# A change to a kernel

A Trainium2 kernel in Tile. Each change is traced through the code before it is run; then its result is given, and at the end why.

## The inputs

From the reference program:

~~~python
D_MODEL = 1024
BATCH = 1
SEQ = 128
DEPTH = 2
DEC_BATCH = 1
DEC_SEQ = 512
PAST_LEN = 128
GRID_W = 64
HEAD_DIM = 64
N_HEADS_NA = 8
N_HEADS_RWKV = 8
N_HEADS_DIFF = 8
D_NA = N_HEADS_NA * HEAD_DIM
D_RWKV = N_HEADS_RWKV * HEAD_DIM
D_DIFF = N_HEADS_DIFF * 2 * HEAD_DIM
NA_KH = 8
NA_KW = 16
DECAY_LORA = 64
ICL_LORA = 64
GATE_LORA = 128
P_RWKV = 3 * D_RWKV + DECAY_LORA + ICL_LORA + GATE_LORA
P_EVEN = 3 * D_NA + P_RWKV
RWKV_SPLITS = (D_RWKV, 2 * D_RWKV, 3 * D_RWKV, 3 * D_RWKV + DECAY_LORA, 3 * D_RWKV + DECAY_LORA + ICL_LORA)
D_FF = -(-(8 * D_MODEL) // (3 * 256)) * 256
N_EVEN = (DEPTH + 1) // 2
N_ODD = DEPTH // 2
Q_BLOCK = 128
ROPE_F = HEAD_DIM // 4
ROPE_BASE = 10000.0
NORM_EPS = 1e-6
GN_EPS = 64e-5
kernel_name = "hybrid_diffusion_na_rwkv7_diffattn_step"
~~~

The reference program's inputs, by name, type and shape:

~~~text
x_prompt: float32 [1, 128, 1024]
x_sample: float32 [1, 512, 1024]
c: float32 [1, 1024]
cache_na_k: float32 [1, 1, 128, 8, 64]
cache_na_v: float32 [1, 1, 128, 8, 64]
state_rwkv: float32 [1, 1, 2, 8, 64, 64]
cache_diff_k: float32 [1, 1, 128, 8, 128]
cache_diff_v: float32 [1, 1, 128, 8, 128]
c_ctx: float32 [1024]
w_ada: float32 [2, 1024, 6144]
b_ada: float32 [2, 6144]
norm_mix: float32 [2, 1024]
norm_ffn: float32 [2, 1024]
norm_final: float32 [1024]
w_in_even: float32 [1, 1024, 3328]
w_out_even: float32 [1, 1024, 1024]
na_rpb: float32 [1, 8, 15, 31]
rw_mu: float32 [1, 2, 1792]
rw_w0: float32 [1, 2, 512]
rw_w2: float32 [1, 2, 64, 512]
rw_a0: float32 [1, 2, 512]
rw_a2: float32 [1, 2, 64, 512]
rw_kk: float32 [1, 512]
rw_ka: float32 [1, 512]
rw_bonus: float32 [1, 2, 8, 64]
rw_g2: float32 [1, 128, 512]
rw_lnw: float32 [1, 512]
rw_lnb: float32 [1, 512]
w_qkv_diff: float32 [1, 1024, 3072]
w_out_diff: float32 [1, 1024, 1024]
diff_lam_q: float32 [1, 2, 64]
diff_lam_k: float32 [1, 2, 64]
diff_subln: float32 [1, 128]
ffn_w1: float32 [2, 1024, 2816]
ffn_w3: float32 [2, 1024, 2816]
ffn_w2: float32 [2, 2816, 1024]
~~~

## The kernel

This version passes the check below. Parts that the changes do not touch are left out, as marked.

~~~python
import math
from contextlib import ExitStack
import numpy as np
import concourse.bass as bass
import concourse.tile as tile
from concourse import mybir
from concourse._compat import with_exitstack
F32 = mybir.dt.float32
F32R = mybir.dt.float32r
I32 = mybir.dt.int32
AF = mybir.ActivationFunctionType
ALU = mybir.AluOpType
AX = mybir.AxisListType
PSUM = bass.MemoryType.PSUM
P = 128
D = 1024
KT = D // P
TS = 512
TP = 128
T = TS + TP
HT = T // 2
GW = 64
NFF = 22
# ... lines 24 to 29 stand in the diff
NEG = -1.0e30
NORM_EPS = 1e-6
GN_EPS = 64e-5
LAM_INIT = 0.8 - 0.6 * math.exp(-0.3 * 1)
CDEC = math.exp(-0.5)
RPW = 64
NA_TILES = ((0, 2), (0, 3), (1, 3), (2, 2))
NA_KIND = (0, 1, 1, 2)
NA_COFF = (16, 0, 0, 0)
NA_MW = (256, 384, 256)
# ... lines 40 to 42 left out
for _n, _w in (("norm", 40), ("bada", 96), ("mu", 28), ("w0", 8), ("a0", 8), ("kk", 4), ("ka", 4),
               ("lnw", 4), ("lnb", 4), ("bon", 8), ("c", 16), ("sub", 1)):
    SMALL[_n] = (_o, _w)
    _o += _w
# ... lines 47 to 53 stand in the diff
NCONST = _o
NKEEP = CONST["ind8"][0]
def bc(ap, pos, n):
    l = [list(x) for x in ap.ap]
    l.insert(pos, [0, n])
    return bass.AP(ap.tensor, ap.offset, l)
@with_exitstack
def tile_backbone(ctx: ExitStack, tc: tile.TileContext, I, O, stop=99):
    nc = tc.nc
    V, A, G, PE, SY = nc.vector, nc.scalar, nc.gpsimd, nc.tensor, nc.sync
    const = ctx.enter_context(tc.tile_pool(name="const", bufs=1))
    SM = ctx.enter_context(tc.tile_pool(name="SM", bufs=4))
    uid = [0]
    def nm(s):
        uid[0] += 1
        return f"{s}{uid[0]}"
    cur = {"lo": V}
    def unit(shape, dt=F32, name="u"):
        return cur["u"].tile(shape, dt, tag="u", name=nm(name))
    def tmp(shape, dt=F32, name="t", pool=None):
        return (pool or cur["t"]).tile(shape, dt, tag="t", name=nm(name))
# ... lines 75 to 84 left out
    def cv(n):
        o, w = CONST[n]
        return cst[:, o:o + w] if o < NKEEP else cur["cst"][:, o - NKEEP:o - NKEEP + w]
    ident, e0, gm = cv("ident"), cv("e0"), cv("gm")
# ... lines 89 to 92 left out
    def ps1(pool, name="ps"):
        return pool.tile([P, 512], F32, tag="ps", name=nm(name))
    def ps2(pool, name="pp"):
        return pool.tile([P, 2, 512], F32, tag="pp", name=nm(name))
    def pair(pool, name="pr"):
        return [ps1(pool, name), ps1(pool, name)]
    def hv(ap, h):
        return ap[:, HT * h:HT * h + HT]
    cs = const.tile([P, KT, 32], F32, name="cs")
    G.memset(cs, 0.0)
    A.activation(cs[:, :, 0:2], sv("c").rearrange("p (k s) -> p k s", s=2), AF.Silu)
# ... lines 104 to 117 stand in the diff
        pt = ps1(pool, "pt")
        for j in range(4):
            PE.transpose(pt[:, 128 * j:128 * j + 128], sb[:, 128 * j:128 * j + 128], ident)
        V.tensor_reduce(out=ada[l][:, 4 * n:4 * n + 4, :],
                        in_=pt.rearrange("p (j g m) -> p j m g", j=4, g=4)[:, :, 0:2, :], axis=AX.X, op=ALU.add)
        b = sv("bada")[:, 48 * l + 4 * n:48 * l + 4 * n + 4]
        V.tensor_tensor(ada[l][:, 4 * n:4 * n + 4, :], ada[l][:, 4 * n:4 * n + 4, :], bc(b, 2, 2), ALU.add)
    def ada_gain(l, which):
        i = 2 * l + which
# ... lines 127 to 146 stand in the diff
        hh, hl = [], []
        for u in range(KT // 2):
            a = unit([P, 2, T], F32R, "hh")
            b = unit([P, 2, T], F32R, "hl")
# ... lines 151 to 165 left out
    fill = [None]
    class later:
        def __enter__(self):
            if fill[0] is not None:
                self.at = tc.cur_priority
                tc.cur_priority = fill[0]
        def __exit__(self, *a):
            if fill[0] is not None:
                fill[0] = tc.cur_priority
                tc.cur_priority = self.at
    def load_w(src, kn, cols):
        at = tc.cur_priority
        tc.cur_priority = max(0, at - AHEAD[0])
        raw = cur["wr"].tile([P, kn * cols], F32, tag="wr", name=nm("wr"))
        n = kn * cols
        SY.dma_start(raw[:, 0:n], src)
        wh = cur["ws"].tile([P, kn * cols], F32R, tag="wh", name=nm("wh"))
        wl = cur["ws"].tile([P, kn * cols], F32R, tag="wl", name=nm("wl"))
        A.copy(wh[:, 0:n], raw[:, 0:n])
        cur["lo"].tensor_tensor(wl[:, 0:n], raw[:, 0:n], wh[:, 0:n], ALU.subtract)
        tc.cur_priority = at
        return (wh[:, 0:n].rearrange("p (k c) -> p k c", k=kn), wl[:, 0:n].rearrange("p (k c) -> p k c", k=kn))
# ... lines 188 to 190 left out
        pr = cur["p"].tile([P, 2, 512], F32, tag=tag, name=nm("pp"))
# ... lines 192 to 198 left out
    def proj(ws, hh, hl, pp, halves=(0, 1)):
# ... lines 200 to 208 left out
    def resid(xk, pp, gate, m, halves=(0, 1), nx=None):
# ... lines 210 to 283 left out
        acc = tmp([P, T], name="acc")
# ... lines 285 to 293 left out
        pss = ps2(pp, "pss")
# ... lines 295 to 297 left out
        r4 = rsqrt4(pss[:, 0, 0:160], NORM_EPS, 1.0 / D)
        pr = ps2(pp, "pr")
# ... lines 300 to 302 left out
    def ffn(l, hh, hl, xs, nx):
        gate = ada[l][:, 40:48, :]
        with tc.tile_pool(name=f"xf{l}", bufs=6, reuse_waits="tile") as X:
# ... lines 306 to 330 left out
            for m in range(KT - LAST):
                down(m, (0, 1))
            for h in range(2):
                for m in range(KT - LAST, KT):
# ... lines 335 to 342 stand in the diff
    def lpool(st, name, bufs, **kw):
        return st.enter_context(tc.tile_pool(name=name, bufs=bufs, reuse_waits="tile", **kw))
    def prio(n):
        tc.cur_priority = n
    with tc.tile_pool(name="c0", bufs=1) as c0:
        rst = ExitStack()
        UA = rpool(rst, "UA", 8)
        cur["u"] = UA
        with ExitStack() as st:
            pp = lpool(st, "ppi", 2, space=PSUM)
# ... lines 353 to 362 stand in the diff
            dbg("d_h", hh[3].bitcast(F32))
# ... lines 364 to 371 stand in the diff
        V.tensor_scalar(muc, muc, -1.0, 1.0, op0=ALU.mult, op1=ALU.add)
        w0h = c0.tile([P, 8], F32, name="w0h")
# ... lines 374 to 383 left out
        G.memset(zt, 1.0)
        G.memset(zt.rearrange("p (c t) -> p c t", t=64)[:, :, 0], 0.0)
        lora = c0.tile([P, T], F32, name="lora")
        glo = c0.tile([P, T], F32, name="glo")
# ... lines 388 to 399 stand in the diff
            ps = ps1(pp, "pj")
            k = 0
# ... lines 402 to 409 stand in the diff
            ws = halves(I["w_in_u"][ti])
            u = tmp([P, T], name="us")
            uv = u[:, 0:TS].rearrange("p (r c) -> p c r", r=8)
            ps = half_proj(ws, 0)
            A.copy(uv[:, 0:40, :], ps[:, 0:HT].rearrange("p (c r) -> p c r", r=8))
            yield 3.2
# ... lines 416 to 451 stand in the diff
            V.tensor_scalar(glo, glo, 0.5, 0.5, op0=ALU.mult, op1=ALU.add)
        def qk_proj(which, p):
            t = tmp([P, T], name="qk")
            ws = halves(I["w_in_qk"][4 * which + p])
            for h in range(2):
# ... lines 457 to 484 stand in the diff
            for _ in gen:
# ... lines 486 to 493 stand in the diff
        for h in range(8):
# ... lines 495 to 498 left out
                         bass.AP(w.tensor, w.offset + 7 * 48, [[720, 16], [-48, 8], [1, 384]]))
# ... lines 500 to 505 stand in the diff
        def rev(ap):
# ... lines 507 to 510 left out
        BXB = 3
# ... lines 512 to 515 left out
        St = [[c0.tile([P, 2, P], F32, name=nm("S")) for _ in range(2)] for _ in range(2)]
        for g in range(2):
            for j in range(2):
# ... lines 519 to 530 stand in the diff
            for d in range(2):
# ... lines 532 to 536 left out
                th = tmp([P, T], name="th", pool=TE)
# ... lines 538 to 540 left out
                pa = pair(qe, "pa")
# ... lines 542 to 544 left out
                at = tmp([P, T], name="at", pool=TE)
                for h in range(2):
                    A.activation(hv(at, h if d == 0 else 1 - h), fl(pa[h][:, 0:HT]), AF.Tanh, scale=0.5,
                                 bias=a0h[:, 4 * d + p:4 * d + p + 1])
# ... lines 549 to 558 stand in the diff
                V.tensor_scalar(kt, at, sv("ka")[:, p:p + 1], kac[:, p:p + 1], op0=ALU.mult, op1=ALU.add)
                V.tensor_tensor(kt, kt, fl(kTp), ALU.mult)
                bon = sv("bon")[:, 4 * d + p:4 * d + p + 1]
                if d == 0:
                    V.tensor_scalar_mul(bs, kt, bon)
                else:
# ... lines 565 to 571 stand in the diff
                else:
                    kk3, r3 = (bass.AP(x.tensor, x[:, :].offset + T - 1, [list(x[:, :].ap[0]), [-64, NCH], [-1, 64]])
                               for x in (kkp, rTp))
                V.tensor_tensor(BX[d][:, :, d, :], c64(at), PI3, ALU.mult)
                V.tensor_tensor(BX[d][:, :, 1 - d, :], c64(kt), PI3, ALU.mult)
# ... lines 577 to 585 stand in the diff
                        pscr = ps1(qe, "psc")
                        for j in range(n):
                            PE.matmul(pscr[:, 128 * j:128 * j + 128], lhsT=BX[d][HS[h], c + j],
                                      rhs=KR[d][HS[h], c + j], start=True, stop=True)
                        pv = pscr[:, 0:128 * n].rearrange("p (c t) -> p c t", t=128)
                        V.tensor_tensor(Am[d][:, h, c:c + n, :], pv[:, :, 0:64], bc(mk[:, 0:64], 1, n), ALU.mult)
                        V.tensor_tensor(Bm[d][:, h, c:c + n, :], pv[:, :, 64:128], bc(mk[:, 64:128], 1, n), ALU.mult)
                for q in range(2):
# ... lines 594 to 609 stand in the diff
            ai, mi = (x.rearrange("p c a t -> p (c a t)")[0:nb, 0:1024] for x in (ai_, mi_))
            SY.dma_start(mi, I["eye"][0:nb, :])
# ... lines 612 to 614 left out
            for j in range(31):
# ... lines 616 to 619 left out
                V.tensor_tensor(t3, bc(ai[:, rows, jj], 2, w), bc(mi[:, jj, cols], 1, jj), ALU.mult)
# ... lines 621 to 632 stand in the diff
                uvd = UV[d].rearrange("p (b e) f -> p b e f", e=2)
                for b0 in (0, 4):
                    pv = ps1(qe, "pvt")
# ... lines 636 to 641 left out
            AXV = role("BX", [P, NCH, P], BXB)
            for i0 in range(0, NCH, 4):
                n = min(4, NCH - i0)
                px = ps1(qe, "pax")
                for d in range(2):
                    for j in range(n):
                        for h in range(2):
                            c = chunk(d, i0 + j)
                            PE.matmul(px[OWN[d], 128 * j + 64 * h:128 * j + 64 * h + 64], lhsT=Am[d][OTH[d], h, c, :],
                                      rhs=UV[d][OTH[d], c, HS[h]], start=True, stop=True, skip_group_check=True)
                A.copy(AXV[:, i0:i0 + n].rearrange("p c f -> p (c f)"), px[:, 0:128 * n])
            for d in range(2):
                for q in range(2):
# ... lines 655 to 662 stand in the diff
            f_, g_ = slice(0, 32), slice(32, 64)
# ... lines 664 to 670 stand in the diff
                    for d in range(2):
                        PE.matmul(pm[GR[d], 32 * c:32 * c + 32], lhsT=Am[d][FR[d], h, c, g_],
# ... lines 673 to 679 stand in the diff
                    for d in range(2):
                        PE.matmul(pm[FR[d], 32 * c:32 * c + 32], lhsT=Q1[GR[d], h * NCH + c],
# ... lines 682 to 688 stand in the diff
                s = St[g][i % 2]
# ... lines 690 to 722 left out
                for d in range(2):
# ... lines 724 to 727 left out
                    for h in range(2):
                        PE.matmul(py[HS[h], 64 * d:64 * d + 64], lhsT=UV[d][:, cs_[d], HS[h]],
                                  rhs=Bm[d][:, h, cs_[d], :], start=zero, stop=True, skip_group_check=True)
# ... lines 731 to 744 stand in the diff
                V.tensor_tensor(c64(y)[:, c0_:c0_ + n, :], AXV[:, c0_:c0_ + n, 0:64], yr, ALU.add)
# ... lines 746 to 751 left out
            for h in range(2):
# ... lines 753 to 776 stand in the diff
            V.scalar_tensor_tensor(out=y, in0=y, scalar=sv("lnb")[:, p:p + 1], in1=vTp, op0=ALU.add, op1=ALU.add)
# ... lines 778 to 801 stand in the diff
            G.memset(z128, 0.0)
            def softmax_rows(sps, bm, n):
                s = tmp([P, 512], name="s", pool=TN)
                mx = SM.tile([P, 2], F32, tag="mx", name=nm("mx"), bufs=8)
                V.tensor_tensor_reduce(out=s[:, 0:n], in0=sps, in1=bm, scale=-0.125, scalar=1.0e38, op0=ALU.add,
                                       op1=ALU.min, accum_out=mx[:, 0:1])
                sm = SM.tile([P, 2], F32, tag="sm", name=nm("sm"), bufs=8)
# ... lines 809 to 814 stand in the diff
                st = tmp([P, 512], name="st", pool=TN)
# ... lines 816 to 831 stand in the diff
                    bt = N.tile([P, 8, 48], F32, tag="bt", name=nm("bt"))
                    SY.dma_start(bt.rearrange("p r c -> p (r c)"), dbt[h])
                    G.tensor_scalar_mul(bt, bt, 8.0)
                    bmh = []
                    for kd in range(3):
                        nk = NA_MW[kd]
# ... lines 838 to 840 left out
                        G.tensor_tensor(bm[:, 128:128 + nk].rearrange("p (c r) -> p c r", r=8),
                                        bt.rearrange("p r c -> p c r")[:, co:co + nk // 8, :],
# ... lines 843 to 851 stand in the diff
                    for hh_ in range(2):
                        hs = slice(64 * hh_, 64 * hh_ + 64)
                        sp = ps1(qn, "sna")
                        qs = q[hs, 128 * b:128 * b + 128]
# ... lines 856 to 865 stand in the diff
                        for hh_ in range(2):
                            hs = slice(64 * hh_, 64 * hh_ + 64)
# ... lines 868 to 906 stand in the diff
        lst.close()
# ... lines 908 to 913 left out
    cur["t"] = ctx.enter_context(tc.tile_pool(name="TT", bufs=5))
    cur["wr"] = ctx.enter_context(tc.tile_pool(name="WR", bufs=2))
    cur["ws"] = ctx.enter_context(tc.tile_pool(name="WS", bufs=3))
    XP = ctx.enter_context(tc.tile_pool(name="XP", bufs=4))
    cur["u"] = ctx.enter_context(tc.tile_pool(name="U", bufs=14))
    cur["ac"] = ctx.enter_context(tc.tile_pool(name="AC", bufs=2))
    PP = ctx.enter_context(tc.tile_pool(name="PP", bufs=1, space=PSUM))
    class Bufs:
        def tile(self, shape, dt, tag, name):
            return PP.tile(shape, dt, tag=tag, name=name, bufs=2)
# ... lines 924 to 950 left out
    hh, hl = nx.hh, nx.hl
# ... lines 952 to 957 left out
    hh, hl = nx.hh, nx.hl
# ... lines 959 to 962 left out
    with tc.tile_pool(name="c1", bufs=1, reuse_waits="tile") as c1, tc.tile_pool(name="VT", bufs=2, reuse_waits="tile") as VT, \
            tc.tile_pool(name="m1", bufs=2, reuse_waits="tile") as m1, \
            tc.tile_pool(name="TA", bufs=5, reuse_waits="tile") as TA:
# ... lines 966 to 975 left out
        V.tensor_reduce(out=ls, in_=lt, axis=AX.X, op=ALU.add)
# ... lines 977 to 1074 left out
            def stage_b(qt, e, dg, n):
                at = tmp([P, T], name="at", pool=TA)
                for b0 in range(0, n // P, 4):
                    nb = min(4, n // P - b0)
                    pt = one()
                    for i in range(nb):
                        PE.matmul(pt[:, P * i:P * i + P], lhsT=e[:, P * (b0 + i):P * (b0 + i) + P], rhs=dg,
                                  start=True, stop=True)
                    A.copy(at[:, P * b0:P * (b0 + nb)], pt[:, 0:P * nb])
                return at
# ... lines 1085 to 1118 left out
        nxt = [qk_head(0, "as"), v_pair(0, "t")]
        low = 8000000
# ... lines 1121 to 1149 left out
        hh, hl = nx.hh, nx.hl
# ... lines 1151 to 1169 left out
def _wpack(w, cols):
    k, n = w.shape
    return np.ascontiguousarray(w.reshape(k // P, P, n // cols, cols).transpose(2, 1, 0, 3).reshape(n // cols, P, -1))
def _vpack(w, g):
    k, n = w.shape
    w = w.reshape(KT, P, n).transpose(1, 0, 2)
    return np.concatenate([w[:, :, c:c + g].reshape(P, -1) for c in range(0, n, g)], -1)
# ... lines 1177 to 1179 left out
def _consts():
    c = {}
    r = np.arange(P)
# ... lines 1183 to 1196 stand in the diff
    c["bdm"] = bd / f(64)
    s, t = (r % 64)[:, None], (r % 64)[None]
    c["mk"] = np.where((r < 64)[None], s < t, s <= t).astype(f)
# ... lines 1200 to 1204 left out
    for kd, b in ((0, 0), (1, 1), (2, 3)):
        t0, nt = NA_TILES[b]
        ck = (128 * t0 + np.arange(128 * nt)) // 8
# ... lines 1208 to 1222 left out
    return dict(const=out, na_mask=nam, rope=rope, eye=eye)
def pack(inp):
# ... lines 1225 to 1241 left out
    put("bon", _vec(i["rw_bonus"][0].reshape(2, 512)))
    put("c", np.stack([i["c"][0], i["c_ctx"]], -1).reshape(KT, P, 2).transpose(1, 0, 2).reshape(P, 16))
    put("sub", i["diff_subln"][0][:, None])
# ... lines 1245 to 1252 stand in the diff
    o["w3"] = np.stack([_wpack(i["ffn_w3"][l], 128) for l in range(2)])
    o["w2"] = np.stack([np.stack([_wpack(i["ffn_w2"][l][h * HFF * P:(h + 1) * HFF * P], 128) for h in range(2)])
# ... lines 1255 to 1261 left out
    st = i["state_rwkv"][0, 0].transpose(0, 1, 3, 2)
    s0 = np.zeros((2, 4, P, P), np.float32)
# ... lines 1264 to 1271 left out
    o["rpb"] = rp
    o["df_ckT"] = i["cache_diff_k"][0, 0].transpose(1, 2, 0)
# ... lines 1274 to 1286 stand in the diff
    return tuple(np.ascontiguousarray(a) for a in (yp, ys, nk, nv, st, dk, dv))
def kernel(**inputs):
# ... lines 1289 to 1292 left out
    arrays, I, O = {}, {}, {}
    for n, a in arrs.items():
        arrays[f"in_{n}"] = a
        I[n] = nc.dram_tensor(f"in_{n}", a.shape, mybir.dt.from_np(a.dtype), kind="ExternalInput").ap()
    for n, s in OUTS.items():
        O[n] = nc.dram_tensor(f"out_{n}", s, F32, kind="ExternalOutput").ap()
# ... lines 1299 to 1302 left out
~~~

## The check

Each version is built for the chip and then run in the instruction-level simulator with its race detector on. The run must end, and the outputs must be finite and agree with the reference within bounds. A version can fail by a data race, a semaphore race, a deadlock, NaN or inf, wrong values, a read of memory that it has not written, or a refusal by the build. The simulator fills memory that was never written with NaN and refuses most reads of bytes that still belong to an earlier tile. Tile gives a tile its slot at its first write; tiles of one tag take their slots in the order in which the code first writes them, while other ready work may be reordered; a deadlock over slots is found when the kernel is built.

## Change 1, to the kernel above

~~~diff
--- before.py
+++ after.py
@@ -24,6 +24,9 @@
 HFF = NFF // 2
 NCH = T // 64
 LAST = 4
+NTN = 8
+NTD = 8
+NWS = 3
 LB = 1
 LC = 1
 WMAX = KT * P
@@ -47,7 +50,7 @@
 NSMALL = _o
 CONST = {}
 _o = 0
-for _n, _w in (("ident", 128), ("e0", 128), ("gm", 4), ("ind8", 128), ("selp", 512), ("bd", 128),
+for _n, _w in (("ident", 128), ("e0", 128), ("gm", 4), ("ind8", 32), ("selp", 128), ("bd", 128),
                ("bdm", 128), ("mk", 128)):
     CONST[_n] = (_o, _w)
     _o += _w
@@ -104,14 +107,14 @@
     def ada_chunk(l, n, pool, tp=None):
         pa = ps1(pool, "pa")
         wts = []
-        for k2 in range(4):
-            w = cur["wr"].tile([P, 2, 512], F32, tag="wr", name=nm("wa"))
-            SY.dma_start(w, I["w_ada"][l, n, :, 2 * k2:2 * k2 + 2, :])
+        for k in range(KT):
+            w = tmp([P, 512], name="wa", pool=tp)
+            SY.dma_start(w, I["w_ada"][l, n, :, k, :])
             wts.append(w)
         for hi in range(2):
             for g in range(4):
                 k = g + 4 * hi
-                PE.matmul(pa[32 * g:32 * g + 32, :], lhsT=cs[:, k, :], rhs=wts[k // 2][:, k % 2, :],
+                PE.matmul(pa[32 * g:32 * g + 32, :], lhsT=cs[:, k, :], rhs=wts[k],
                           start=hi == 0, stop=hi == 1, skip_group_check=True)
         sb = tmp([P, 512], name="adas", pool=tp)
         A.copy(sb, pa)
@@ -127,20 +130,22 @@
         g = sv("norm")[:, 8 * i:8 * i + 8]
         V.scalar_tensor_tensor(out=gsc[:, i], in0=ada[l][:, 24 * which + 8:24 * which + 16, :], scalar=1.0,
                                in1=bc(g, 2, 2), op0=ALU.add, op1=ALU.mult)
-    def rsqrt4(pss, eps, scale, floor=None, np_=P, ng=4):
-        m = SM.tile([P, 160], F32, tag="rm", name=nm("rm"), bufs=2)[0:np_]
+    def rsqrt4(pss, eps, scale, floor=None, np_=P, ng=4, pool=None):
+        pool = pool or SM
+        m = pool.tile([P, 160], F32, tag="rm", name=nm("rm"), bufs=1)[0:np_]
         if floor is not None:
             V.tensor_scalar_max(m, pss, floor)
         else:
             V.tensor_scalar(m, pss, scale, eps, op0=ALU.mult, op1=ALU.add)
-        s = SM.tile([P, 160], F32, tag="rs", name=nm("rs"), bufs=2)[0:np_]
+        s = pool.tile([P, 160], F32, tag="rs", name=nm("rs"), bufs=1)[0:np_]
         V.tensor_scalar(s.bitcast(I32), m.bitcast(I32), -0.5, float(0x5F3759DF), op0=ALU.mult, op1=ALU.add)
-        t = SM.tile([P, 160], F32, tag="rt", name=nm("rt"), bufs=2)[0:np_]
+        t = pool.tile([P, 160], F32, tag="rt", name=nm("rt"), bufs=1)[0:np_]
         for _ in range(3):
             V.tensor_tensor(t, s, s, ALU.mult)
             V.scalar_tensor_tensor(out=t, in0=t, scalar=-0.5, in1=m, op0=ALU.mult, op1=ALU.mult)
             V.scalar_tensor_tensor(out=s, in0=t, scalar=1.5, in1=s, op0=ALU.add, op1=ALU.mult)
-        r4 = SM.tile([P, 4, 160], F32, tag="r4", name=nm("r4"), bufs=2)[0:np_, 0:ng]
+        r4 = (tmp([P, T], name="r4").rearrange("p (a b) -> p a b", a=4) if pool is not SM else
+              SM.tile([P, 4, 160], F32, tag="r4", name=nm("r4"), bufs=1))[0:np_, 0:ng]
         V.tensor_tensor(r4, bc(s, 1, ng), bc(gm[0:np_, 0:ng], 2, 160), ALU.mult)
         return r4.rearrange("p a b -> p (a b)")
     def norm_apply(xs, pr, i, shift):
@@ -335,8 +340,7 @@
                     down(m, (h,))
                 nx.done(h)
     du = tc.dram_tile([4, 4, P, T], F32, name="du")
-    dn = tc.dram_tile([2, 4, P, T], F32, name="dn")
-    dvn = tc.dram_tile([5, P, 512], F32, name="dvn")
+    dn = tc.dram_tile([3, 4, P, T], F32, name="dn")
     do = tc.dram_tile([8, P, T], F32, name="do")
     def rpool(st, name, bufs, **kw):
         return st.enter_context(tc.tile_pool(name=name, bufs=bufs, side="right", reuse_waits="tile", **kw))
@@ -353,10 +357,10 @@
             pq = lpool(st, "psi", 2, space=PSUM)
             cur["t"] = lpool(st, "TTi", 6)
             xpi = lpool(st, "XPi", 4)
-            cur["wr"] = lpool(st, "WAi", 8)
+            WA = lpool(st, "WAi", 18)
             xs = load_x(xpi)
             for n in (0, 1, 2, 3):
-                ada_chunk(0, n, pq)
+                ada_chunk(0, n, pq, tp=WA)
             ada_gain(0, 0)
             pr = norm_bcast(sumsq(xs), pp)
             hh, hl = norm_apply(xs, pr, 0, ada[0][:, 0:8, :])
@@ -364,8 +368,7 @@
             del xs
         cur["cst"] = c0.tile([P, NCONST - NKEEP], F32, name="cst2")
         SY.dma_start(cur["cst"], I["const"][:, NKEEP:])
-        ind8 = cv("ind8").rearrange("p (a b) -> p a b", a=4)
-        selp = cv("selp").rearrange("p (a b) -> p a b", a=4)
+        ind8, selp = cv("ind8"), cv("selp")
         mu = sv("mu").rearrange("p (a t) -> p a t", a=2)
         muc = c0.tile([P, 14], F32, name="muc")
         V.tensor_tensor(muc, mu[:, 0], mu[:, 1], ALU.add)
@@ -388,12 +391,15 @@
         lst = ExitStack()
         R = lpool(lst, "rw", 1)
         TE = lpool(lst, "TE", 4)
+        TM = lpool(lst, "TM", 2)
+        TG = lpool(lst, "TG", 3)
         qe = lpool(lst, "qe", 2, space=PSUM)
         qc = lpool(lst, "qc", 1, space=PSUM)
         pp = rpool(rst, "pp0", 3, space=PSUM)
         cur["t"] = rpool(rst, "TTa", 4)
         cur["wr"] = rpool(rst, "WRa", 3)
-        cur["ws"] = rpool(rst, "WSa", 4)
+        cur["ws"] = rpool(rst, "WSa", NWS)
+        RS = rpool(rst, "RSa", 1)
         def halves(src):
             return [load_w(src[:, 512 * i:512 * i + 512], 4, 128) for i in range(2)]
         def half_proj(ws, h):
@@ -402,8 +408,9 @@
             for wh, wl in ws:
                 for j in range(wh.shape[1]):
                     for wi, (wt, ht) in enumerate(((wh, hh[k]), (wh, hl[k]), (wl, hh[k]))):
-                        PE.matmul(ps[:, 0:HT], lhsT=wt[:, j, :], rhs=ht[:, HT * h:HT * h + HT],
-                                  start=k == 0 and wi == 0, stop=k == KT - 1 and wi == 2)
+                        with later():
+                            PE.matmul(ps[:, 0:HT], lhsT=wt[:, j, :], rhs=ht[:, HT * h:HT * h + HT],
+                                      start=k == 0 and wi == 0, stop=k == KT - 1 and wi == 2)
                     k += 1
             return ps
         def rw_proj(ti, out):
@@ -416,36 +423,38 @@
             ps = half_proj(ws, 1)
             A.copy(uv[:, 40:64, :], ps[:, 0:TS - HT].rearrange("p (c r) -> p c r", r=8))
             A.copy(u[:, TS:T], ps[:, TS - HT:HT])
-            V.tensor_scalar_mul(out, u, muc[:, ti:ti + 1])
+            A.activation(out, u, AF.Copy, scale=muc[:, ti:ti + 1])
             for (b0, b1) in ((0, TS), (TS, T)):
                 V.scalar_tensor_tensor(out=out[:, b0 + 1:b1], in0=u[:, b0:b1 - 1], scalar=mu[:, 0, ti:ti + 1],
                                        in1=out[:, b0 + 1:b1], op0=ALU.mult, op1=ALU.add)
                 V.scalar_tensor_tensor(out=out[:, b0:b1 - 1], in0=u[:, b0 + 1:b1], scalar=mu[:, 1, ti:ti + 1],
                                        in1=out[:, b0:b1 - 1], op0=ALU.mult, op1=ALU.add)
             yield 3.2
-        def k_proj(p):
+        def kkrv_proj(p):
             k_ = tmp([P, T], name="k")
             yield from rw_proj(4 + p, k_)
-            SY.dma_start(du[0, p], k_)
+            G.dma_start(du[0, p], k_)
             sq = tmp([P, T], name="ksq")
             A.activation(sq, k_, AF.Square, scale=sv("kk")[:, p:p + 1])
+            yield from rv_proj(2, 0, p)
             pk = ps1(pp, "pk")
             for j in range(4):
-                PE.matmul(pk[32 * j:32 * j + 32, 0:160], lhsT=ind8[:, p, :], rhs=sq[:, 160 * j:160 * j + 160],
+                PE.matmul(pk[32 * j:32 * j + 32, 0:160], lhsT=ind8, rhs=sq[:, 160 * j:160 * j + 160],
                           start=True, stop=True, skip_group_check=True)
-            r4k = rsqrt4(pk[:, 0:160], None, 1.0, floor=1e-12)
-            kk_ = tmp([P, T], name="kk")
+            r4k = rsqrt4(pk[:, 0:160], None, 1.0, floor=1e-12, pool=RS)
+            yield from rv_proj(3, 8, p)
+            kk_ = sq
             for h in range(2):
                 pr = ps1(pp, "pkk")
-                PE.matmul(pr[:, 0:HT], lhsT=selp[:, p, :], rhs=hv(r4k, h), start=True, stop=True)
+                PE.matmul(pr[:, 0:HT], lhsT=selp, rhs=hv(r4k, h), start=True, stop=True)
                 V.scalar_tensor_tensor(out=hv(kk_, h), in0=hv(k_, h), scalar=sv("kk")[:, p:p + 1], in1=pr[:, 0:HT],
                                        op0=ALU.mult, op1=ALU.mult)
-            SY.dma_start(du[1, p], kk_)
+            G.dma_start(du[1, p], kk_)
             yield 1.3
         def rv_proj(i, t0, p):
             rv = tmp([P, T], name="rv")
             yield from rw_proj(t0 + p, rv)
-            SY.dma_start(du[i, p], rv)
+            G.dma_start(du[i, p], rv)
         def g_proj():
             yield from rw_proj(13, glo)
             A.activation(glo, glo, AF.Tanh, scale=0.5)
@@ -457,28 +466,13 @@
                 A.copy(hv(t, h), half_proj(ws, h)[:, 0:HT])
                 if h == 0:
                     yield 3.2
-            SY.dma_start(dn[which, p], t)
-            if which == 1:
-                SY.dma_start(O["na_kT"][p], t[:, TS:T])
+            G.dma_start(dn[which, p], t)
+            if which >= 1:
+                G.dma_start(O["na_kT" if which == 1 else "na_vT"][p], t[:, TS:T])
             yield 3.2
-        def v_proj(c):
-            ws_ = [load_w(I["w_in_v"][:, KT * c + 512 * i:KT * c + 512 * i + 512], 2, 256) for i in range(4)]
-            for i in range(5):
-                acc = ps1(pp, "pv")
-                for k in range(KT):
-                    wh, wl = ws_[k // 2]
-                    for wi, (wt, ht) in enumerate(((wh, hh[k]), (wh, hl[k]), (wl, hh[k]))):
-                        PE.matmul(acc[:, 0:256], lhsT=ht[:, 128 * i:128 * i + 128], rhs=wt[:, k % 2, :],
-                                  start=k == 0 and wi == 0, stop=k == KT - 1 and wi == 2)
-                t = tmp([P, T], name="vt")
-                A.copy(t[:, 0:256], acc[:, 0:256])
-                SY.dma_start(dvn[i, :, c:c + 256], t[:, 0:256])
-                yield 2.6
         def proj_units():
-            seq = [(qk_proj, 0, 0), (qk_proj, 1, 0), (g_proj,), (qk_proj, 0, 1), (qk_proj, 1, 1),
-                   (k_proj, 1), (rv_proj, 2, 0, 1), (rv_proj, 3, 8, 1), (k_proj, 2), (rv_proj, 2, 0, 2), (rv_proj, 3, 8, 2),
-                   (qk_proj, 0, 2), (qk_proj, 1, 2), (qk_proj, 0, 3), (qk_proj, 1, 3),
-                   (v_proj, 0), (v_proj, 256), (k_proj, 3), (rv_proj, 2, 0, 3), (rv_proj, 3, 8, 3)]
+            seq = [(g_proj,), (kkrv_proj, 1), (kkrv_proj, 2), (kkrv_proj, 3)]
+            seq += [(qk_proj, w, p) for p in range(4) for w in range(3)]
             for f_, *args in seq:
                 yield from f_(*args)
         def run(gen):
@@ -486,8 +480,7 @@
                 pass
         run(rw_proj(12, lora))
         A.activation(lora[0:64], lora[0:64], AF.Tanh)
-        for g in (k_proj(0), rv_proj(2, 0, 0), rv_proj(3, 8, 0)):
-            run(g)
+        run(kkrv_proj(0))
         dbw = tc.dram_tile([8, 16, 15, 48], F32, name="dbw")
         dbt = tc.dram_tile([8, P, 384], F32, name="dbt")
         rp = I["rpb"]
@@ -500,6 +493,9 @@
         def c64(ap):
             return ap.rearrange("p (c t) -> p c t", t=64)
         def role(tag, shape, bufs):
+            return R.tile(shape, F32, tag=tag, name=nm(tag), bufs=bufs)
+        alt = [None]
+        def role2(p, tag, shape, bufs):
             return R.tile(shape, F32, tag=tag, name=nm(tag), bufs=bufs)
         def cps(tag, bufs):
             return qc.tile([P, 512], F32, tag=tag, name=nm(tag), bufs=bufs)
@@ -519,12 +515,11 @@
                 G.memset(St[g][j], 0.0)
         def chunk(d, i):
             return i if d == 0 else (i + 2) % NCH
-        def rwkv_pair(p):
+        def prep(p):
             kTp, kkp, rTp = (role(t_, [P, T], 1) for t_ in ("k", "kk", "r"))
             for i, t_ in enumerate((kTp, kkp, rTp)):
                 SY.dma_start(t_, du[i, p])
             bs = role("bs", [P, T], 2)
-            SY.dma_start(St[0][0], I["s0"][:, p].rearrange("d k v -> k d v"))
             Pe = role("pe", [P, 2, NCH], 2)
             KR, BX, Am, Bm, UV, BXT = {}, {}, {}, {}, {}, {}
             scr = tc.dram_tile([2, 2, 2, NCH, 32, 32], F32, name=nm("scr"))
@@ -549,10 +544,10 @@
                 V.tensor_scalar_add(th, th, 1.0)
                 V.tensor_scalar(at, at, 0.5, 0.5, op0=ALU.mult, op1=ALU.add)
                 V.tensor_tensor_scan(out=th, data0=zt, data1=th, initial=0.0, op0=ALU.mult, op1=ALU.add)
-                PU = role("PU", [P, 2, T], 1)
-                Pc, Pi = PU[:, 0], PU[:, 1]
+                Pi = tmp([P, T], name="Pi", pool=TE)
+                A.activation(Pi, th, AF.Exp, scale=0.5 * CDEC)
+                Pc = th
                 A.activation(Pc, th, AF.Exp, scale=-0.5 * CDEC)
-                A.activation(Pi, th, AF.Exp, scale=0.5 * CDEC)
                 P3, PI3 = c64(Pc), c64(Pi)
                 G.tensor_copy(Pe[:, d, :], P3[:, :, 63])
                 kt = tmp([P, T], name="kt", pool=TE)
@@ -565,7 +560,7 @@
                     V.scalar_tensor_tensor(out=bs, in0=rev(kt[:, :]), scalar=bon, in1=bs, op0=ALU.mult, op1=ALU.add)
                     G.tensor_tensor(bs, bs, rTp, ALU.mult)
                 V.scalar_tensor_tensor(out=at, in0=at, scalar=-1.0, in1=fl(kkp), op0=ALU.mult, op1=ALU.mult)
-                KR[d] = role("KR", [P, NCH, 2, 64], 2)
+                KR[d] = role2(p, "KR", [P, NCH, 2, 64], 2)
                 BX[d] = role("BX", [P, NCH, 2, 64], BXB)
                 if d == 0:
                     kk3, r3 = c64(kkp), c64(rTp)
@@ -577,9 +572,9 @@
                 V.tensor_tensor(KR[d][:, :, 0, 1:64], kk3[:, :, 1:64], P3[:, :, 0:63], ALU.mult)
                 G.tensor_copy(KR[d][:, :, 0, 0], kk3[:, :, 0])
                 V.tensor_tensor(KR[d][:, :, 1, :], r3, P3, ALU.mult)
-                yield 5
+            for d in range(2):
                 Am[d] = role("Am", [P, 2, NCH, 64], 2)
-                Bm[d] = role("Bm", [P, 2, NCH, 64], 2)
+                Bm[d] = role2(p, "Bm", [P, 2, NCH, 64], 2)
                 for h in range(2):
                     for c in range(0, NCH, 4):
                         n = min(4, NCH - c)
@@ -594,16 +589,16 @@
                     r0 = 64 * d + 32 * q
                     SY.dma_start(scr[d, q].rearrange("h c r x -> r (h c) x"),
                                  Am[d][r0:r0 + 32, :, :, 32 * q:32 * q + 32].rearrange("p h c x -> p (h c) x"))
+            for d in range(2):
                 G.tensor_tensor(BX[d].rearrange("p c a t -> p c (a t)"), BX[d].rearrange("p c a t -> p c (a t)"),
-                                bc(P3[:, :, 63], 2, 128), ALU.mult)
-                BXT[d] = role("BXT", [P, NCH, P], 2)
+                                bc(Pe[:, d, :], 2, 128), ALU.mult)
+                BXT[d] = role2(p, "BXT", [P, NCH, P], 2)
                 for c in range(0, NCH, 4):
                     n = min(4, NCH - c)
                     px = ps1(qe, "pbt")
                     for j in range(n):
                         PE.transpose(px[:, 128 * j:128 * j + 128], BX[d][:, c + j].rearrange("p a t -> p (a t)"), ident)
                     A.copy(BXT[d][:, c:c + n].rearrange("p c f -> p (c f)"), px[:, 0:128 * n])
-                yield 5
             nb = 8 * NCH
             ai_ = role("BX", [P, NCH, 2, 64], BXB)
             mi_ = role("BX", [P, NCH, 2, 64], BXB)
@@ -621,12 +616,17 @@
                 V.tensor_tensor(mi[:, rows, cols], mi[:, rows, cols], t3, ALU.add)
             scr2 = tc.dram_tile([2, 2, 2, NCH, 32, 32], F32, name=nm("scr"))
             SY.dma_start(scr2.rearrange("d q h c r x -> (d q h c) (r x)"), mi.rearrange("p r x -> p (r x)"))
+            return dict(bs=bs, Pe=Pe, KR=KR, Am=Am, Bm=Bm, BXT=BXT, scr2=scr2)
+        def mid(p, x):
+            Am, scr2 = x["Am"], x["scr2"]
+            SY.dma_start(St[0][0], I["s0"][:, p].rearrange("d k v -> k d v"))
             MT = role("MT", [P, 2, NCH, 64], 1)
+            UV = {}
             for d in range(2):
-                vTp = tmp([P, T], name="vT", pool=TE)
+                vTp = tmp([P, T], name="vT", pool=TM)
                 SY.dma_start(vTp, du[3, p])
                 if d == 1:
-                    vr = tmp([P, T], name="vr", pool=TE)
+                    vr = tmp([P, T], name="vr", pool=TM)
                     A.copy(vr, rev(vTp[:, :]))
                     vTp = vr
                 UV[d] = role("UV", [P, NCH, P], 2)
@@ -655,8 +655,7 @@
                     r0 = 64 * d + 32 * q
                     SY.dma_start(MT[r0:r0 + 32, :, :, 32 * q:32 * q + 32].rearrange("p h c x -> p (h c) x"),
                                  scr2[d, q].rearrange("h c r x -> r (h c) x"))
-            yield 28
-            MF = tmp([P, 2 * NCH, 32], name="MF", pool=TE)
+            MF = tmp([P, 2 * NCH, 32], name="MF", pool=TM)
             MTv = MT.rearrange("p h c t -> p (h c) t")
             FR = [slice(0, 32), slice(64, 96)]
             GR = [slice(32, 64), slice(96, 128)]
@@ -664,7 +663,7 @@
             for d in range(2):
                 G.memset(MTv[GR[d], :, f_], 0.0)
                 V.transpose(out=MF[FR[d]], in_=MTv[FR[d], :, f_])
-            Q1 = tmp([P, 2 * NCH, 32], name="Q1", pool=TE)
+            Q1 = tmp([P, 2 * NCH, 32], name="Q1", pool=TM)
             for h in range(2):
                 pm = cps("c", 2)
                 for c in range(NCH):
@@ -673,7 +672,6 @@
                                   rhs=MF[FR[d], h * NCH + c], start=True, stop=True, skip_group_check=True)
                 for d in range(2):
                     A.copy(Q1[GR[d], NCH * h:NCH * h + NCH].rearrange("p c x -> p (c x)"), pm[GR[d], 0:32 * NCH])
-            yield 3
             for h in range(2):
                 pm = cps("c", 2)
                 for c in range(NCH):
@@ -682,7 +680,9 @@
                                   rhs=MT[GR[d], h, c, g_], start=True, stop=True, skip_group_check=True)
                 for d in range(2):
                     A.copy(MT[FR[d], h, :, g_], pm[FR[d], 0:32 * NCH].rearrange("p (c x) -> p c x", x=32))
-            yield 5
+            x.update(MT=MT, UV=UV, AXV=AXV)
+        def chain(p, x):
+            bs, Pe, KR, Bm, BXT, MT, UV, AXV = (x[n] for n in ("bs", "Pe", "KR", "Bm", "BXT", "MT", "UV", "AXV"))
             def step(g, i):
                 cs_ = [chunk(d, i) for d in range(2)]
                 zero = i == 8
@@ -731,14 +731,12 @@
                 A.copy(AXV[:, i], py[:, 0:128])
             for i in range(8):
                 step(0, i)
-                yield 3.2
                 if i < 2:
                     step(1, 8 + i)
-                    yield 2
             for d in range(2):
                 for h in range(2):
                     SY.dma_start(O["st"][d, 2 * p + h], St[1][0][HS[h], d, HS[h]])
-            y = tmp([P, T], name="y", pool=TE)
+            y = tmp([P, T], name="y", pool=TG)
             ya = AXV[:, :, :]
             for c0_, n, i1 in ((0, 8, 7), (8, 2, 9)):
                 yr = bass.AP(ya.tensor, ya.offset + P * i1 + 127, [list(ya.ap[0]), [-P, n], [-1, 64]])
@@ -753,24 +751,23 @@
                 PE.matmul(pmn[h][:, 0:HT], lhsT=cv("bdm"), rhs=hv(y, h), start=True, stop=True)
             for h in range(2):
                 V.tensor_tensor(hv(y, h), hv(y, h), pmn[h][:, 0:HT], ALU.subtract)
-            sq = tmp([P, T], name="ysq", pool=TE)
+            sq = tmp([P, T], name="ysq", pool=TG)
             A.activation(sq, y, AF.Square)
             pg = cps("y", 1)
             for j in range(4):
-                PE.matmul(pg[32 * j:32 * j + 32, 0:160], lhsT=ind8[:, p, :], rhs=sq[:, 160 * j:160 * j + 160],
+                PE.matmul(pg[32 * j:32 * j + 32, 0:160], lhsT=ind8, rhs=sq[:, 160 * j:160 * j + 160],
                           start=True, stop=True, skip_group_check=True)
             r4g = rsqrt4(pg[:, 0:160], GN_EPS, 1.0 / 64.0)
             pr = gps()
             for h in range(2):
-                PE.matmul(pr[h][:, 0:HT], lhsT=selp[:, p, :], rhs=hv(r4g, h), start=True, stop=True)
+                PE.matmul(pr[h][:, 0:HT], lhsT=selp, rhs=hv(r4g, h), start=True, stop=True)
             for h in range(2):
                 V.scalar_tensor_tensor(out=hv(y, h), in0=hv(y, h), scalar=sv("lnw")[:, p:p + 1], in1=pr[h][:, 0:HT],
                                        op0=ALU.mult, op1=ALU.mult)
-            yield 3
             pb = gps()
             for h in range(2):
                 PE.matmul(pb[h][:, 0:HT], lhsT=cv("bd"), rhs=hv(bs, h), start=True, stop=True)
-            vTp = tmp([P, T], name="vT", pool=TE)
+            vTp = tmp([P, T], name="vT", pool=TG)
             SY.dma_start(vTp, du[3, p])
             for h in range(2):
                 V.tensor_tensor(hv(vTp, h), hv(vTp, h), pb[h][:, 0:HT], ALU.mult)
@@ -778,24 +775,23 @@
             pgt = gps()
             for h in range(2):
                 PE.matmul(pgt[h][:, 0:HT], lhsT=g2[:, 128 * p:128 * p + 128], rhs=hv(glo, h), start=True, stop=True)
-            for h in range(2):
-                V.tensor_tensor(hv(y, h), hv(y, h), pgt[h][:, 0:HT], ALU.mult)
-            bw = tmp([P, T], name="bw", pool=TE)
-            A.copy(bw[:, 0:TS].rearrange("p (c r) -> p c r", r=8), y[:, 0:TS].rearrange("p (r c) -> p c r", r=8))
-            A.copy(bw[:, TS:T], y[:, TS:T])
+            bw = sq
+            bv = bw[:, 0:TS].rearrange("p (c r) -> p r c", r=8)
+            for h, (r0, r1) in enumerate(((0, 5), (5, 8))):
+                n = 64 * (r1 - r0)
+                V.tensor_tensor(bv[:, r0:r1, :], y[:, 64 * r0:64 * r1].rearrange("p (r c) -> p r c", c=64),
+                                pgt[h][:, 0:n].rearrange("p (r c) -> p r c", c=64), ALU.mult)
+            V.tensor_tensor(bw[:, TS:T], y[:, TS:T], pgt[1][:, TS - HT:HT], ALU.mult)
             SY.dma_start(do[4 + p], bw)
-            yield 3
-        def dense_units():
-            yield from proj_units()
-            SY.dma_start(O["na_v"], dvn[4])
+        def open_b():
             rst.close()
-            yield "attn"
             N = rpool(rst, "na", 1)
-            TN = rpool(rst, "TN", 4)
-            TD = rpool(rst, "TD", 2)
-            cur["wr"] = rpool(rst, "WRb", 4)
+            TN = rpool(rst, "TN", NTN)
+            TD = rpool(rst, "TD", NTD)
             qn = rpool(rst, "qn", 2, space=PSUM)
             qa = rpool(rst, "qa", 1, space=PSUM)
+            return N, TN, TD, qn, qa
+        def dense_b(N, TN, TD, qn, qa):
             nam = N.tile([P, 896], F32, name="nam")
             SY.dma_start(nam, I["na_mask"])
             z128 = N.tile([P, P], F32, name="z128")
@@ -809,6 +805,8 @@
                 A.activation(s[:, 0:n], s[:, 0:n], AF.Exp, scale=-1.0, bias=mx[:, 0:1], accum_out=sm[:, 0:1])
                 V.reciprocal(sm[:, 1:2], sm[:, 0:1])
                 V.tensor_scalar_mul(s[:, 0:n], s[:, 0:n], sm[:, 1:2])
+                return s, n
+            def turn_rows(s, n):
                 pt = ps1(qn, "pt")
                 for i in range(n // 128):
                     PE.transpose(pt[:, 128 * i:128 * i + 128], s[:, 128 * i:128 * i + 128], ident)
@@ -816,16 +814,20 @@
                 A.copy(st[:, 0:n], pt[:, 0:n])
                 return st
             def na_pair(p):
-                qk = [N.tile([P, T], F32, tag=f"nqk{i}", name=nm("nqk")) for i in range(2)]
-                for i in range(2):
-                    SY.dma_start(qk[i], dn[i, p])
-                q, k = qk
-                vv = N.tile([P, 6, P], F32, tag="nv", name=nm("nv"))
-                SY.dma_start(vv[:, 1:6, :], dvn[:, :, 128 * p:128 * p + 128].rearrange("i t f -> t i f"))
+                q, k, vf = [N.tile([P, T], F32, tag=f"nqk{i}", name=nm("nqk"), bufs=2) for i in range(3)]
+                for i, x in enumerate((q, k, vf)):
+                    SY.dma_start(x, dn[i, p])
+                vv = N.tile([P, 6, P], F32, tag="nv", name=nm("nv"), bufs=2)
+                for i0 in (0, 4):
+                    n = min(4, 5 - i0)
+                    pv = ps1(qn, "pvt")
+                    for i in range(n):
+                        PE.transpose(pv[:, 128 * i:128 * i + 128], vf[:, 128 * (i0 + i):128 * (i0 + i) + 128], ident)
+                    A.copy(vv[:, 1 + i0:1 + i0 + n, :].rearrange("p i f -> p (i f)"), pv[:, 0:128 * n])
                 SY.dma_start(vv[:, 0, :], I["na_cv"][:, 128 * p:128 * p + 128])
-                ck = N.tile([P, P], F32, tag="nck", name=nm("nck"))
+                ck = N.tile([P, P], F32, tag="nck", name=nm("nck"), bufs=2)
                 SY.dma_start(ck, I["na_ckT"][:, p, :])
-                ot = N.tile([P, T], F32, tag="not", name=nm("not"))
+                ot = vf
                 bms = []
                 for hh_ in range(2):
                     h = 2 * p + hh_
@@ -843,9 +845,8 @@
                                         nam[:, NA_MO[kd]:NA_MO[kd] + nk].rearrange("p (c r) -> p c r", r=8), ALU.add)
                         bmh.append(bm)
                     bms.append(bmh)
-                yield 0.1
-                for b in range(5):
-                    sts = []
+                def stage_a(b):
+                    out = []
                     if b < 4:
                         t0, nt = NA_TILES[b]
                         nk = 128 * nt
@@ -856,10 +857,15 @@
                         if b < 4:
                             PE.matmul(sp[:, 0:128], lhsT=qs, rhs=ck[hs, :], start=True, stop=True)
                             PE.matmul(sp[:, 128:128 + nk], lhsT=qs, rhs=k[hs, 128 * t0:128 * t0 + nk], start=True, stop=True)
-                            sts.append(softmax_rows(sp[:, 0:128 + nk], bms[hh_][NA_KIND[b]], 128 + nk))
+                            out.append(softmax_rows(sp[:, 0:128 + nk], bms[hh_][NA_KIND[b]], 128 + nk))
                         else:
                             PE.matmul(sp[:, 0:128], lhsT=qs, rhs=k[hs, TS:T], start=True, stop=True)
-                            sts.append(softmax_rows(sp[:, 0:128], z128, 128))
+                            out.append(softmax_rows(sp[:, 0:128], z128, 128))
+                    return out
+                def stage_b(b, ss):
+                    sts = [turn_rows(*x) for x in ss]
+                    if b < 4:
+                        t0, nt = NA_TILES[b]
                     vi = [0] + [1 + t0 + i for i in range(nt)] if b < 4 else [5]
                     po = ps1(qn, "po")
                     for i, v_ in enumerate(vi):
@@ -868,39 +874,50 @@
                             PE.matmul(po[hs, 0:128], lhsT=vv[:, v_, hs], rhs=sts[hh_][:, 128 * i:128 * i + 128],
                                       start=i == 0, stop=i == len(vi) - 1, skip_group_check=True)
                     A.copy(ot[:, 128 * b:128 * b + 128], po[:, 0:128])
-                    yield 3.4 if b < 4 else 1
-                SY.dma_start(do[p], ot)
-            fill = [(0, n) for n in range(4, 12)] + [(1, n) for n in range(12)]
+                def end():
+                    SY.dma_start(do[p], ot)
+                return stage_a, stage_b, end
+            todo = [(0, n) for n in range(4, 12)] + [(1, n) for n in range(12)]
+            prev = None
             for p in range(4):
-                for b, x in enumerate(na_pair(p)):
-                    yield x
-                    if b < 5:
-                        ada_chunk(*fill[5 * p + b], qa, tp=TD)
-                        yield 3
-        dense = dense_units()
-        bank = [0.0]
-        low = [10000000]
-        def weave(x, hard):
-            bank[0] += x
-            at = tc.cur_priority
-            if not hard:
-                tc.cur_priority = low[0]
-            while bank[0] > 0:
-                c = next(dense, None)
-                if c is None:
-                    break
-                if not isinstance(c, str):
-                    bank[0] -= c
-            if not hard:
-                low[0] = tc.cur_priority
-                tc.cur_priority = at
+                sa, sb, end = na_pair(p)
+                for b in range(5):
+                    x = sa(b)
+                    if prev is not None:
+                        prev[0](*prev[1:3])
+                        if prev[3]:
+                            prev[3]()
+                    prev = (sb, b, x, end if b == 4 else None)
+                    ada_chunk(*todo[5 * p + b], qa, tp=TD)
+            prev[0](*prev[1:3])
+            prev[3]()
+        def base(p):
+            return 1000000 + 100000 * p
+        prio(100000)
+        cur["lo"] = G
+        fill[0] = 5000000
+        run(proj_units())
+        low, fill[0] = fill[0], None
+        cur["lo"] = V
+        prio(base(0) - 50000)
+        nxt = prep(0)
+        prio(base(0) - 30000)
+        mid(0, nxt)
+        pools = open_b()
+        prio(low)
+        dense_b(*pools)
+        end = tc.cur_priority
         for p in range(4):
-            tc.cur_priority = 100000 * (p + 1)
-            for x in rwkv_pair(p):
-                weave(*(x if isinstance(x, tuple) else (x, False)))
-        tc.cur_priority = low[0]
-        for _ in dense:
-            pass
+            now = nxt
+            if p < 3:
+                prio(base(p) + 50000)
+                nxt = prep(p + 1)
+            prio(base(p))
+            chain(p, now)
+            if p < 3:
+                prio(base(p + 1) - 30000)
+                mid(p + 1, nxt)
+        prio(end)
         dbg("d_ona", do[1])
         dbg("d_orw", do[5])
         rst.close()
@@ -1183,14 +1200,13 @@
     f = np.float32
     c["ident"] = np.eye(P, dtype=f)
     c["e0"] = np.repeat((r % 32 == 0)[:, None], P, 1).astype(f)
-    ind = np.zeros((P, 4, 32), f)
-    sel = np.zeros((P, 4, P), f)
-    for p in range(4):
-        for h in range(2):
-            ind[64 * h:64 * h + 64, p, 2 * p + h] = 1
-            sel[r % 32 == 2 * p + h, p, 64 * h:64 * h + 64] = 1
-    c["ind8"] = ind.reshape(P, -1)
-    c["selp"] = sel.reshape(P, -1)
+    ind = np.zeros((P, 32), f)
+    sel = np.zeros((P, P), f)
+    for h in range(2):
+        ind[64 * h:64 * h + 64, h] = 1
+        sel[r % 32 == h, 64 * h:64 * h + 64] = 1
+    c["ind8"] = ind
+    c["selp"] = sel
     c["gm"] = (r[:, None] // 32 == np.arange(4)[None]).astype(f)
     bd = (r[:, None] // 64 == r[None] // 64).astype(f)
     c["bd"] = bd
@@ -1245,8 +1261,7 @@
     o["small"] = sm
     o["w_ada"] = i["w_ada"].reshape(2, KT, P, 12, 512).transpose(0, 3, 2, 1, 4)
     w = i["w_in_even"][0]
-    o["w_in_qk"] = _wpack(w[:, 0:1024], 128)
-    o["w_in_v"] = _vpack(w[:, 1024:1536], 256)
+    o["w_in_qk"] = _wpack(w[:, 0:1536], 128)
     o["w_in_u"] = _wpack(w[:, 1536:], 128)
     o["w_out0"] = _wpack(i["w_out_even"][0], 128)
     o["w1"] = np.stack([_wpack(i["ffn_w1"][l], 128) for l in range(2)])
@@ -1274,13 +1289,13 @@
     o["df_cv"] = i["cache_diff_v"][0, 0].reshape(P, 1024)
     o["lam"] = np.stack([i["diff_lam_q"][0], i["diff_lam_k"][0]])
     return {k: np.ascontiguousarray(v) for k, v in o.items()}
-OUTS = {"yT": (KT, P, T), "na_kT": (4, P, P), "na_v": (P, 512), "st": (2, 8, 64, 64), "df_kT": (8, P, P), "df_v": (P, 1024)}
+OUTS = {"yT": (KT, P, T), "na_kT": (4, P, P), "na_vT": (4, P, P), "st": (2, 8, 64, 64), "df_kT": (8, P, P), "df_v": (P, 1024)}
 def unpack(r):
     y = r["yT"].reshape(D, T).T
     yp = y[TS:][None]
     ys = _uncm(y[:TS])[None]
     nk = r["na_kT"].reshape(8, 64, P).transpose(2, 0, 1)[None, None]
-    nv = r["na_v"].reshape(1, 1, P, 8, 64)
+    nv = r["na_vT"].reshape(8, 64, P).transpose(2, 0, 1)[None, None]
     st = r["st"].transpose(0, 1, 3, 2)[None, None]
     dk = r["df_kT"].transpose(2, 0, 1)[None, None]
     dv = r["df_v"].reshape(1, 1, P, 8, P)
~~~

### Trace

1. The hunks, in order.
- Constants NTN=8, NTD=8, NWS=3; `ind8` shrinks to 32 columns, `selp` to 128.
- `ada_chunk`: eight [P,512] weight tiles through `tmp(..., pool=tp)`, tag "t".
- `rsqrt4`: new `pool` argument, tags rm/rs/rt at bufs=1, `r4` from `tmp` when the pool is not SM.
- `dn` grows to 3 planes, `dvn` goes; WAi has 18 bufs.
- New pools TM (2), TG (3), RSa (1); WSa drops to 3; `half_proj` matmuls run under `later()`.
- `rw_proj` scale moves to ScalarE; `kkrv_proj` merges k, r, v with `kk_ = sq`; stores move to GpSimd DMAs; `v_proj` is replaced by `qk_proj` with which=2.
- `rwkv_pair` splits into `prep`, `mid`, `chain`; role PU goes, `Pi` comes from TE, `Pc = th`; the d loop splits in three; `bw = sq`.
- `open_b`/`dense_b`: TN 8, TD 8, q/k/vf bufs=2, V transposed on TensorE, stages a and b pipelined.
- New driver order; host constants, packing and `na_vT`.

2. `ada_chunk` slots. In the first phase WA has 18 slots and one chunk takes nine tiles. In `dense_b`, `tp=TD` has 8 slots: w0..w7 fill them, and `sb` is the ninth. Does `sb` block? It needs one w slot, freed when the `pa` matmuls finish, and `A.copy(sb, pa)` depends on those matmuls anyway. The next chunk's w7 takes the slot of `sb`, whose transposes need only `pt`. `qa` has bufs=1: `pt` follows `pa`, which the copy into `sb` releases. No cycle.

3. `kkrv_proj` in TTa, 4 slots, tag "t". Order of first writes: `u` (1), `k_` (2), `u` released, `sq` (2 live), then `u` and `rv` for r (4 live), both released after the shifts and the DMA. `r4 = tmp([P, T])` makes k_, sq, r4 live (3).
The second `rv_proj(3, 8, p)` writes `u` (4 live). Then `A.activation(out, u, AF.Copy, scale=...)` writes `rv` while reading `u`: a fifth tile. Which slot can free? `u` is read by that very instruction. `k_` is released after the `scalar_tensor_tensor` that writes `kk_`; `sq` is `kk_` and is held to its DMA; `r4` is released after the `pkk` matmuls.
Those `pkk` matmuls are later in the code but read only `selp` and `r4k`, and other ready work may be reordered. They need tiles of tag "ps" in pp0 (3 bufs), first written after the two `pj` tiles of this `rw_proj`. Both `pj` tiles are drained by `A.copy` into `u`, which already has its slot. So the two `pr` tiles get banks, `r4` is read and released, and `rv` takes that slot. The peak of five resolves, through reordering only.

4. WSa at 3. `halves` takes two `wh` and two `wl`, all read by both `half_proj` calls: 2 live of 3 per tag. Sufficient.

5. TE in `prep`, 4 slots. Per d the printed tiles are th, at, Pi, kt, four in all. `Pi` reads `th` before the in-place Exp, a dependency that Tile tracks. `t3` is allocated in lines left out. The third loop now reads `Pe[:, d, :]`, the copy of `P3[:, :, 63]`, so `th` is no longer held and d=1 can take d=0's slots after `KR[0]`, `BX[0]` are written.

6. Role "BX", BXB = 3, in code order. `prep(0)`: BX0, BX1, mi_, ai_. `ai_` takes a slot once BX0's transposes finish. `mid(0)`: AXV(0), live until `y` in `chain(0)`. `prep(1)`: BX0', BX1', mi', ai', then `chain(0)`. With AXV(0), ai', mi' the three slots are full but BX0', BX1' are released by then, provided their readers run. Those readers write Am', Bm' and BXT'.

7. Roles KR, Bm, BXT at bufs=2. `role2` ignores `alt` and `p`; it is the same allocation as `role`. `prep(0)` fills both slots of each tag, and `chain(0)` reads them in `step`. `prep(1)` is written before `chain(0)` and its first writes of KR' need a slot held until `chain(0)` ends its steps. Can `chain(0)` run first? It has the lower priority number, `base(0)` against `base(0)+50000`, and reordering is allowed unless it shares a tag with a blocked tile of `prep(1)`.
Tags first written in `chain`: TG "t", `cps("y", 1)`, `cps("c", ...)` where used, SM rm/rs/rt/r4, and `gps()`. `prep` uses TE, `qe` "ps" and the roles. The step phase of `chain(0)` releases KR, Bm, BXT. The allocations in `step` and the body of `gps` are in lines left out. Even with `gps` on `qe`, its tiles come after the steps: `prep(1)` then proceeds, needing BX slots with AXV(0) live, two free for BX0', BX1', and its `qe` tiles all precede `ai'`. `bs` and `Pe` have 2 bufs, one for each p. Am' needs Am(0) released, which `mid(0)` does. On the printed lines the chain closes without a cycle.

8. `mid` in TM, 2 slots: vT(0), vT(1), vr, MF, Q1. `vr` needs vT(0)'s slot, freed by its transposes; MF and Q1 are live together, two of two. `St[0][0]` is loaded in `mid(p+1)`, written after `chain(p)`, so the write follows the reads. `MT` (1) and `UV` (2) are rewritten only after `chain(p)`.

9. `chain` in TG, 3 slots: y, sq, vTp, and `bw = sq`: three. Columns of the gate product: h=0 covers y[0:320] with `pgt[0][:, 0:320]`; h=1 covers 320:512, n=192; the prompt part uses `pgt[1][:, 192:320]`. `bv` as "p r c" of layout (c r) matches the old copy's map. All 640 columns of `bw` are written.

10. SM at bufs=1: m, s, t are separate tags, and each call's tiles are released inside the call or at the matmuls that read `r4`. Calls are sequential in code order.

11. `ind8`/`selp`: head h sums land on row 32j+h; `selp` picks rows with r%32 == h. Other rows hold zero sums, made finite by the floor or eps. Consistent for every p.

12. Attention. TN has 8 slots: s, s of a(b+1), s, s of a(b), st, st: six live. `qn` has 2 banks: each `sp` is drained into `s`, each `pt` into `st`, then `po`. `ot = vf` is overwritten after its transposes. `na_pair(p+1)` is written before the last stage b of pair p, so q, k, vf, vv, ck have bufs=2; the last `sa(4)` uses `z128`, and the `bm` tiles of pair p were last read in `sa(3)`. vv indices 1..4 and 5 are written from `pv`. `w_in_qk[4*2+p]` lies within 12 packs. `G.dma_start` is a plain same-dtype copy; `cur["lo"] = G` touches SBUF only.

13. Pool order and space. `open_b` closes the right-side pools after `mid(0)`; its pools carry `reuse_waits="tile"`. PSUM: qe 2, qc at least 3, pp0 3 or qn+qa 3, as before. SBUF left side: TM and TG add 5×2560 = 12800 B, PU frees 5120, constants free 1920. Right side: WSa frees 4096, RSa adds 1920, SM frees about 4480. Second phase: TN +8 KiB, TD +12 KiB, WRb −16 KiB, q/k/vf about +7.5 KiB. The total cannot be formed; growth is modest.

14. Weighing. No certain fault appears. The riskiest new access is the write of `rv` as fifth tile in TTa, closed by the `pkk` matmuls reading `r4k` and releasing its slot. Next is `prep(p+1)` blocked on KR until the steps of `chain(p)`, closed by disjoint tags. A slot deadlock at build ranks first among residual risks, lack of space second. The forecast is a pass.

Verdict before the run: it passes the check (chance of passing: 57 in 100).

### Result

The version passed the check.

## Why change 1 passed

A near version deadlocked:

~~~text
DeadlockException: Deadlock detected!
Tile bm716_3684 (needed by I-3685, InstMemset from kernel.py::841) is waiting for a slot of tag 'bm00' of pool 'na' (bufs=1); all of that tag's slots are held by bm581_3272.
Tile nqk575_3252 (needed by I-3255, InstDMACopy from kernel.py::819) is waiting for a slot of tag 'nqk2' of pool 'na' (bufs=1); all of that tag's slots are held by nqk445_2853.
Tile nv576_3256 (needed by I-3266, InstDMACopy from kernel.py::827) is waiting for a slot of tag 'nv' of pool 'na' (bufs=1); all of that tag's slots are held by nv446_2857.
[cut]
~~~

From that version to this one:

~~~diff
--- before.py
+++ after.py
@@ -815,8 +815,8 @@
                 return st
             def na_pair(p):
-                q, k, vf = [N.tile([P, T], F32, tag=f"nqk{i}", name=nm("nqk")) for i in range(3)]
+                q, k, vf = [N.tile([P, T], F32, tag=f"nqk{i}", name=nm("nqk"), bufs=2) for i in range(3)]
                 for i, x in enumerate((q, k, vf)):
                     SY.dma_start(x, dn[i, p])
-                vv = N.tile([P, 6, P], F32, tag="nv", name=nm("nv"))
+                vv = N.tile([P, 6, P], F32, tag="nv", name=nm("nv"), bufs=2)
                 for i0 in (0, 4):
                     n = min(4, 5 - i0)
@@ -826,5 +826,5 @@
                     A.copy(vv[:, 1 + i0:1 + i0 + n, :].rearrange("p i f -> p (i f)"), pv[:, 0:128 * n])
                 SY.dma_start(vv[:, 0, :], I["na_cv"][:, 128 * p:128 * p + 128])
-                ck = N.tile([P, P], F32, tag="nck", name=nm("nck"))
+                ck = N.tile([P, P], F32, tag="nck", name=nm("nck"), bufs=2)
                 SY.dma_start(ck, I["na_ckT"][:, p, :])
                 ot = vf
~~~

The weakest place is the new pipelining in `dense_b`: `na_pair(p + 1)` is written before `prev[0](*prev[1:3])` and `prev[3]()` finish pair p. The deciding rule comes from the check's statement: tiles of one tag are first written in code order, and a slot cycle is refused at build.

In the near version `nqk2` and `nv` had one slot, as the message prints. The load `SY.dma_start(x, dn[i, p])` of the next `vf` waits for the old `vf`. Through `ot = vf` that tile lives until `SY.dma_start(do[p], ot)`, after the last `stage_b`. That stage needs `pt` and `po`, tag "ps" of `qn`, written in code after the next pair's `pv = ps1(qn, "pvt")`, whose transposes read the waiting `vf`. The printed message does not name this "ps" link; it is the likely closing edge. `vv` is held the same way, being read by `lhsT=vv[:, v_, hs]` in that stage.

`bufs=2` on `nqk{i}` and `nv` gives the next pair a free slot, so `pv` fills and drains. The `bm00` wait is likely downstream: its holder is read in `stage_a(0)` of a pair stalled behind the cycle. The tag's allocation is left out but outside the diff. Doubling `q`, `k` and `ck` is likely not needed (not run).

On a chip. No chip run of this version is shown, and a pass in the simulator leaves that open.

The trace in hindsight. Step 12 decided it: it saw `na_pair(p+1)` written before the last stage b and named bufs=2, without spelling out the cycle through `pv`.

Step 12's "six live" stands: `sa(b+1)` writes two `s`, stage b holds two `s` and two `st`, which is six. Step 13's "q/k/vf about +7.5 KiB" holds: old tags nqk0, nqk1, not took 3×2560 B, new take 6×2560 B, +7680 B; but its list leaves out the second slots of `nv` (3072 B) and `nck` (512 B). It also lists `SM` under the right side, while `tc.tile_pool(name="SM", bufs=4)` passes no `side`, unlike `rpool`; the 4480 B itself is right.

Steps 5 and 7 rested on left-out lines (`t3`, `step`, `gps`), step 13 on an unformed total. The pass settles these and the fifth TTa tile of step 3, for build and simulator only.

To carry over. When a loop is pipelined so that the next item's loads are written before the previous item's last stage, and both sides draw on one PSUM tag in code order, check that every tile that last stage still reads or writes (aliases such as `ot = vf` included) has a second slot.
